# A change to a kernel

A Trainium2 kernel in raw Bass. Each change is traced through the code before it is run; then its result is given, and at the end why.

## The inputs

From the reference program:

~~~python
D_MODEL = 1024
BATCH = 1
SEQ = 512
DEPTH = 2
GRID_W = 64
EPS = 1e-6
A_HEADS = 8
A_KV_HEADS = 2
A_HEAD_DIM = 64
A_GROUP = A_HEADS // A_KV_HEADS
A_BLOCK = 128
ROPE_THETA = 10000.0
ROPE_FREQS = A_HEAD_DIM // 4
DN_HEADS = 8
DN_DK = 64
DN_DV = 64
DN_CONV_W = 5
DN_CHUNK = 64
D_FF = 2816
FFN_CONV_W = 3
N_BRANCH = 2
A_Q = A_HEADS * A_HEAD_DIM
A_KV = A_KV_HEADS * A_HEAD_DIM
DN_QK = DN_HEADS * DN_DK
DN_V = DN_HEADS * DN_DV
SPLIT_SIZES = (A_Q, A_KV, A_KV, DN_QK, DN_QK, DN_V, 2 * DN_HEADS, 2 * DN_HEADS, DN_V, N_BRANCH * D_MODEL)
N_IN = A_Q + 2 * A_KV + 2 * DN_QK + 2 * DN_V + 4 * DN_HEADS + N_BRANCH * D_MODEL
HEAD_DIM = 64
Q_BLOCK = 128
NSA_HEADS = 8
NSA_KV_GROUPS = 2
NSA_CMP_LEN = 32
NSA_CMP_STRIDE = 16
NSA_CMP_HIDDEN = 128
NSA_SEL_LEN = 64
NSA_SEL_TOPK = 16
NSA_WINDOW = 512
FORCE_SCORE = 1e9
NSA_WIDTH = NSA_HEADS * HEAD_DIM
NSA_KV_WIDTH = NSA_KV_GROUPS * HEAD_DIM
FOX_HEADS = 8
FOX_WIDTH = FOX_HEADS * HEAD_DIM
MEM_LEN = 256
MEM_HEADS = 4
def setup_inputs(seed=0):
    out = dict(first_inputs(seed))
    for name, value in second_inputs(seed + 1).items():
        if name != "x":
            out[name + "_2"] = value
    return out
def setup_inputs(seed=0):
    import zlib
    import numpy as np
    out = dict(_drawn_inputs(seed))
    spreads = {}
    factors = {'q_norm_g': 8.0,
     'k_norm_g': 8.0,
     'norm_g_2': 4.244,
     'mem_norm_g_2': 8.0,
     'nsa_q_norm_2': 8.0,
     'nsa_k_norm_2': 8.0,
     'cmp_pe_k_2': 8.0,
     'cmp_pe_v_2': 5.955,
     'fox_q_norm_2': 8.0,
     'fox_k_norm_2': 8.0,
     'mem_q_norm_2': 8.0,
     'mem_k_norm_2': 8.0}
    for name, (base, spread) in spreads.items():
        noise = np.random.default_rng([zlib.crc32(name.encode()), seed]).standard_normal(out[name].shape)
        drawn = base * np.exp(spread * noise) if base else spread * noise
        out[name] = jnp.asarray(drawn.astype(out[name].dtype))
    for name, factor in factors.items():
        out[name] = (out[name] * factor).astype(out[name].dtype)
    return out
~~~

## The kernel

This version passes the check below. Parts that the changes do not touch are left out, as marked.

~~~python
import numpy as np
import concourse.bass as bass
from concourse import mybir
from contextlib import ExitStack
import itertools
F32 = mybir.dt.float32
F32R = mybir.dt.float32r
BF16 = mybir.dt.bfloat16
ALU = mybir.AluOpType
ACT = mybir.ActivationFunctionType
X_AX = mybir.AxisListType.X
T = 512
# ... lines 13 to 26 left out
C2 = {"norm": 0, "mem": 8, "qn": 16, "kn": 17, "fq": 20, "fk": 21, "mq": 22, "mk": 23, "pek": 24, "pev": 56}
C2_N = 88
K_ID, K_ONE, K_BO, K_PB, K_TU, K_TL = range(6)
# ... lines 30 to 38 left out
def constants():
# ... lines 40 to 44 left out
    z[:, K_ONE] = 1.0
# ... lines 46 to 93 left out
    for which, span in enumerate(SPANS):
# ... lines 95 to 109 left out
    def up(self, step, by=1):
        assert step not in self.behind, step
        self.value += by
        self.behind[step] = self.value
        return self.sem, by
# ... lines 115 to 120 left out
    def wait_ge(self, signal, value):
        if self.passed.get(id(signal), 0) < value:
            self.passed[id(signal)] = value
            self.e.wait_ge(signal.sem, value)
# ... lines 125 to 127 left out
        self.order, self.number, self.bank, self.tmp, self.marks = [], {}, {}, {}, {}
# ... lines 129 to 136 left out
class Program:
    def __init__(self, e, k, m, d):
        self.e, self.k, self.m, self.d = e, k, m, d
        self.w, self.used, self.made, self.slots = Waits(e), 0, 0, []
    def up(self, name, *step):
        return self.k.named(name).up(step)
    def landed(self, name, *step):
        return self.k.named(name).up(step, 16)
    def at(self, name, *step):
        s = self.k.named(name)
        return s, 1 if self.k.counting else s.known[step]
# ... lines 148 to 152 left out
    def take(self, key):
        buffer, free = self.slots.pop(0)
        self.after(free)
        (self.k.bank if isinstance(self, Tensor) else self.k.tmp)[key] = buffer
        return buffer
# ... lines 158 to 170 left out
    def give(self, key, *free):
        buffer = (self.k.bank if isinstance(self, Tensor) else self.k.tmp)[key]
        self.slots.append((buffer, free))
    def bank(self, key):
        return self.k.bank.get(key, self.m.ps[0][:, :]) if self.k.counting else self.k.bank[key]
    def tmp(self, key):
        return self.k.tmp.get(key, self.m.tmp6[:, 0, :]) if self.k.counting else self.k.tmp[key]
# ... lines 178 to 183 left out
    def const(self, c):
        return self.m.cst[:, c, :] if c < K_N0 else self.m.csta[:, c - K_N0, :]
    def behind(self, mark):
        while self.made < min(self.k.marks.get(mark, 0) + AHEAD, len(self.k.order)):
            self.one_ahead()
    def one_ahead(self):
        self.halves(self.made)
        self.made += 1
    def ahead(self, key, more=AHEAD):
        upto = min(self.k.number[key] + 1 + more, len(self.k.order))
        while self.made < upto:
# ... lines 195 to 201 left out
        for _ in fill:
# ... lines 203 to 206 left out
        for _ in fill:
# ... lines 208 to 241 left out
    for _ in main:
# ... lines 243 to 246 left out
def lanes(attentions, memory, hidden, compressed, *gates):
    rest = abreast(itertools.chain(hidden, compressed), memory, itertools.chain(*gates))
    beside(paced(itertools.chain(*attentions), 2, 1), rest, 1, 1)
    for _ in rest:
        pass
def plugged(steps, plug, turns):
    for n, _ in enumerate(steps):
# ... lines 254 to 256 left out
def delayed(steps, n):
    for _ in range(n):
        yield
    yield from steps
def overlapped(items):
    rest = []
    for head, tail in items:
        for _ in head:
# ... lines 265 to 267 left out
    yield from abreast(*rest)
def spread(steps, n):
    for _ in steps:
        yield
        for _ in range(n - 1):
# ... lines 273 to 275 left out
    for _ in steps:
# ... lines 277 to 287 left out
class Memory:
    def __init__(self, nc, ctx):
# ... lines 290 to 299 left out
        self.tmp6 = sb("tmp", [128, 7, T])
# ... lines 301 to 341 left out
        self.mkT, self.mv = sb("mkT", [128, 4, 256]), sb("mv", [128, 2, T])
        self.bE, self.bPT = sb("E2", [128, 6, T]), sb("PT2", [128, 2, T])
        self.bk, self.bv = sb("k2", [128, 4, T]), sb("v2", [128, 4, T])
        self.sg, self.otok = sb("sg", [128, 4, T]), sb("otok2", [128, 4, T])
        self.g24, self.coef, self.hid = sb("g24", [128, 4, 32]), sb("coef", [128, 8]), sb("hid", [128, 62])
        self.lf = self.otok[:, 0, 0:160].rearrange("p (i n) -> p i n", i=4)
        self.rows, self.inv = sb("rows", [128, 8, 2]), sb("inv", [128, 8, 2])
        self.kcT, self.kcb, self.cw2 = sb("kcT", [128, 31]), sb("kcb", [128, 2, 32]), sb("cw2", [128, 2, 64])
        self.crow, self.rc = sb("crow", [128, T], F32R), sb("rc", [128, 2, 16])
        self.tri = sb("tri", [128, T])
        self.vc, self.cE, self.cPT, self.cR = sb("vc", [128, 2, 128]), sb("cE", [128, T]), sb("cPT", [128, T]), sb("cR", [128, T])
        self.psum = ctx.enter_context(nc.psum_tensor("psum", [128, 8, 512], F32))
        self.ps = [self.psum[:, i, :] for i in range(8)]
# ... lines 355 to 360 stand in the diff
        self.cs = [self.tmp6[:, i, :] for i in (3, 4, 5)]
class Attn:
    def __init__(self, q, k, v, klen, causal, row, E, PT, made, base, tile, dv=64, clear=(), each=None, lag=2):
        self.q, self.k, self.v, self.klen, self.causal, self.row = q, k, v, klen, causal, row
        self.clear, self.each = clear, each
        self.E, self.PT, self.made, self.base, self.tile, self.dv = E, PT, made, base, tile, dv
        self.np, self.first, self.lag = 256 // dv, min(tile, 4), lag
        self.units = [(i, p) for i in range(4) for p in range(self.np)]
    def o(self, bank, p, e):
        n = p if self.dv == 64 else 2 * p + e
# ... lines 371 to 389 left out
def mem_attn(m, l):
    return Attn(lambda p, e, i: m.bq[:, 2 * p + e, tile(i)], lambda p, e, n: m.mkT[:, 2 * p + e, 0:n],
                lambda p, e, c: m.mv[:, c, tile(2 * p + e)], lambda i: 256, False, None, m.bE, m.bPT,
                [("vec_qk", (("B", l), "mq", 3), "out"), ("act_attn", ("B", l), "mv", 1)], 48, 16, 128)
class Tensor(Program):
    def mm(self, out, left, right, first, last):
        return self.e.matmul(out, left, right, start=first, stop=last, skip_group_check=True)
# ... lines 397 to 404 left out
    def lin(self, key, src, kt, hi, lo, made, n=T, amid=None):
        whi, wlo = self.weights(key, src, kt)
        ps = self.take(key)
        for k in range(kt):
            if k == 5 and amid is not None:
                amid()
            self.after(made(k))
# ... lines 412 to 415 left out
    def lin_steps(self, key, src, kt, hi, lo, made, per, free=None):
        whi, wlo = self.weights(key, src, kt)
        n = self.used - 1
        ps = self.take(key)
        for k in range(kt):
            self.after(made(k))
# ... lines 422 to 430 left out
    def lin_wide(self, key, src, hi, lo, made, nt):
        banks = [self.take((key, i)) for i in range(nt)]
        for t in range(4):
            whi, wlo = self.weights((key, "w", t), src[t], 2, 512)
            self.after(made(7))
# ... lines 436 to 447 left out
        ps = self.take((key, "T"))
# ... lines 449 to 451 left out
    def lin_narrow(self, key, src, kt, hi, lo, made, w):
        whi, wlo = self.weights(key, src, kt, w)
        ps = self.take(key)
        for k in range(kt):
            self.after(made(k))
# ... lines 457 to 462 left out
        ps = self.take((key, "T"))
# ... lines 464 to 468 left out
    def turn4(self, ps, src):
        for i in range(4):
            last = self.e.transpose(ps[:, i * 128:(i + 1) * 128], src[:, i * 128:(i + 1) * 128], self.m.cst[:, K_ID, :])
        return last
    def eight(self, ps, left, right, crossed=False):
        for b in range(8):
            for a in range(2):
                last = self.one(ps, left, right, a, b, crossed)
        return last
    def one(self, ps, left, right, a, b, crossed):
# ... lines 479 to 493 stand in the diff
        self.w.wait_ge(*self.at("vec_raw", tag, "acc", 6))
        self.mm(ps, self.const(K_ONE), self.m.rr[:, 1, :], True, False)
        self.w.wait_ge(*self.at("act_raw", tag, "sq", 7))
        self.mm(ps, self.const(K_ONE), self.tmp((tag, "sq", 7)), False, True).then_inc(*self.up("pe_sum", tag))
        self.give((tag, "sum"), ("act_norm", tag, "ln"))
    def normed(self, tag):
        return lambda c: [("vec_norm", tag, "lo", c)]
    def unscaled(self, tag):
        return lambda c: [("vec_raw", tag, "lo", c)]
    def sum_of(self, key, ones, n):
        b1 = self.take((key, "b1"))
        self.w.wait_ge(*self.at("act_qk", key, "sq"))
        self.mm(b1[:, 0:n], self.const(ones), self.tmp((key, "s"))[:, 0:n], True, True).then_inc(*self.up("pe_sum", key))
        self.give((key, "b1"), ("act_qk", key, "ln"))
    def qk(self, key, ones, n=T):
        self.give(key, ("act_qk", key, "sq"))
        self.sum_of(key, ones, n)
    def attention(self, tag, f):
        units, m, lag = f.units, self.m, f.lag
        def score(u):
# ... lines 514 to 516 left out
            self.after(f.made)
# ... lines 518 to 575 left out
    def to_features(self, tag, i, tok, made, free):
        ps = self.take((tag, "F", i))
        self.w.wait_ge(*self.at(*made))
# ... lines 579 to 587 left out
    def layer1(self, l):
# ... lines 589 to 607 left out
        for _ in behind(first, rest, 8, LAG):
# ... lines 609 to 613 left out
        def branch(name, c, gate, w, made, a):
# ... lines 615 to 617 left out
            self.lin((l, name, c), d[w][l, c], 4, a[:, 0], a[:, 1], made)
# ... lines 619 to 652 left out
    def scalars(self, l, hi, lo, ht):
        m, sc = self.m, self.m.sc
        key = (l, "bd")
        yield from self.lin_narrow(key, self.d["wbd"][l], 8, hi, lo, ht, 32)
        self.give((key, "T"), ("vec_dn", key, "bd1"))
        for _ in range(6):
            yield
        ps = self.take((key, "cum"))
        self.w.wait_ge(*self.at("vec_dn", key, "g"))
        self.w.wait_ge(*self.at("dma_csta"))
        for r in range(2):
            self.mm(ps[:, 32 * r:32 * r + 32], self.const(K_TU + r), sc["g"][:, 8 * r:8 * r + 8, :], True, True)
        self.mm(ps[:, 64:128], self.const(K_BO), sc["g"][:, :, :], True, True).then_inc(*self.up("pe_dn", key, "cum"))
# ... lines 666 to 668 left out
        ps = self.take((key, "tot"))
        for a in range(2):
            for e in range(2):
                last = self.mm(ps[:, 32 * a:32 * a + 32].rearrange("p (n i) -> p n i", i=4), self.const(K_EA + 2 * a + e), sc["g"][:, e:16:2, :], e == 0, e == 1)
        last.then_inc(*self.up("pe_dn", key, "tot"))
        self.give((key, "tot"), ("act_dn", key, "egt"))
    def project_begin(self, key, hi, lo, ht):
        l, _, g, s3, j = key
        yield from self.lin_steps(key, self.d["w1"][l, 6 + 4 * s3 + 2 * g + j], 8, hi, lo, ht, 4)
# ... lines 678 to 680 left out
    def project_end(self, key):
        l, _, g, s3, j = key
# ... lines 683 to 692 left out
        self.w.wait_ge(*self.at("act_proj", key, "sq"))
        self.mm(b1, self.const(K_BO), self.tmp((key, "s")), True, True).then_inc(*self.up("pe_proj", key, "sum"))
        self.give((key, "b1"), ("act_proj", key, "ln"))
# ... lines 696 to 704 left out
    def unit(self, l, g, jp, r):
# ... lines 706 to 709 left out
        ps, pq = self.take((key, "g")), self.take((key, "gq"))
# ... lines 711 to 716 left out
        for i in range(4):
            for e in range(2):
                last = self.mm(pq[64 * e:64 * e + 64, i * 128:(i + 1) * 128], B(sc["g"][:, col + e, i:i + 1], 1, 64), self.const(K_TU + r), True, True)
# ... lines 720 to 737 left out
        ps = self.take((key, "AT"))
# ... lines 739 to 771 left out
        ps = self.take((key, "u"))
# ... lines 773 to 785 left out
    def units(self, l, g, r):
        for jp in range(2):
            yield from self.unit(l, g, jp, r)
# ... lines 789 to 851 left out
    def gates(self, l, hi, lo, ht):
        for c in range(4):
            key = (l, "z", c)
            yield from self.lin_steps(key, self.d["w1"][l, 18 + c], 8, hi, lo, ht, 2)
            self.give(key, ("vec_proj", key))
            yield
    def plug(self, l, hi, lo, ht):
        for name, c in PLUGGED:
            yield from self.lin_steps((l, name, "g", c), self.d["w1"][l, (30 if name == "d" else 22) + c], 8, hi, lo, ht, 4, ("act_mix", l, name, c))
    def early(self, l, hi, lo, ht):
        for c in range(4):
            key = (l, "a", "g", c)
            yield from self.lin_steps(key, self.d["w1"][l, 22 + c], 8, hi, lo, ht, 2)
            self.give(key, ("act_mix", l, "a", c))
            yield
    def layer2(self, l):
# ... lines 868 to 888 left out
        def silu_gate(s, c0, per=8):
            for c in range(4):
                key = (L, "s", s, c)
                yield from self.lin_steps(key, wt[l, c0 + c], 8, hi, lo, ht, per)
# ... lines 893 to 896 left out
        def merge_gates():
            for c in range(8):
                key = (L, "mg", 0, c)
                yield from self.lin_steps(key, wt[l, 38 + c], 8, hi, lo, ht, 4)
# ... lines 901 to 910 left out
        lanes([self.attention(L, nsa_attn(m, l, b)) for b in range(2)], self.memory(l),
# ... lines 912 to 914 left out
        for _ in behind(lambda c: self.lin(two(c), wt[l, 14 + c], 8, hi, lo, ht) if c < 8 else next(values),
                        lambda c: self.qk(two(c), K_BO) if c < 8 else None, 9):
            pass
        for _ in values:
# ... lines 919 to 921 left out
        for _ in behind(lambda c: self.lin((L, "mq", c), wt[l, 30 + c], 8, hi, lo, ht) if c < 4 else next(fill),
                        lambda c: self.qk((L, "mq", c), K_ONE) if c < 4 else None, 5):
            pass
        together(fill, self.attention(L, mem_attn(m, l)))
        for _ in merge(2, d["wbm"]):
# ... lines 927 to 932 left out
    def forgetting(self, l, hi, lo, ht):
        m = self.m
        key = (("B", l), "gf")
        yield from self.lin_narrow(key, self.d["wgf"][l], 8, hi, lo, ht, 32)
        self.give((key, "T"), ("act_dn", key, "g"), ("vec_dn", key, "y"))
        yield
        yield
        yield
        ps = self.take((key, "c"))
        step = m.step[:, :, :].rearrange("p a b -> p (a b)")
        self.w.wait_ge(*self.at("vec_dn", key, "lf2"))
        self.w.wait_ge(*self.at("dma_step"))
        for i in range(4):
            last = self.mm(ps[0:40, :], m.lf[:, i, :], step[:, 384 - 128 * i:896 - 128 * i], i == 0, i == 3)
        last.then_inc(*self.up("pe_dn", key, "c"))
        self.give((key, "c"), ("act_dn", key, "crow"), ("vec_dn", key, "crow"))
# ... lines 949 to 958 stand in the diff
                self.lin((L, "mk", c), self.d["wmem"][l, c], 8, m.hm[0], m.hm[1], ht, n=256)
            if c < 4:
                self.give((L, "mk", c), ("act_qk", (L, "mk", c), "sq"))
            if c in (2, 4):
                for n in (c - 2, c - 1):
                    self.sum_of((L, "mk", n), K_ONE, 256)
            yield
        yield
        yield from self.lin_wide((L, "mv"), self.d["wmv"][l], m.hm[0], m.hm[1], ht, 2)
    def hidden(self, l, hi, lo, ht):
# ... lines 969 to 971 left out
        for which in range(2):
# ... lines 973 to 975 left out
            yield from self.lin_steps(key, self.d["w2"][l, 4 + which], 8, hi, lo, ht, 4)
            self.give(key, ("act_qk", key, "kk" if which else "xg"))
            if which == 0:
                b2 = self.take((key, "b2"))
                self.w.wait_ge(*self.at("act_qk", key, "xg"))
                self.mm(b2, self.const(K_PB), self.tmp((key, "xg")), True, True).then_inc(*self.up("pe_sum", key, "swap"))
# ... lines 982 to 1013 left out
    def compressed(self, l):
# ... lines 1015 to 1017 left out
        for i in range(4):
# ... lines 1019 to 1043 left out
            self.give((L, "cO", i), ("vec_cmp", L, "added", i))
            yield
class Scalar(Program):
    def f(self, out, src, func, **kw):
        if func == ACT.Ln:
            self.logs()
        elif func == ACT.Tanh:
            self.has_ln = False
        return self.e.activation(out, src, func, **kw)
    def halves(self, n):
        src, kt, w = self.k.order[n]
        self.w.wait_ge(*self.at(f"dma_w{n % TILES}", n))
        self.f(self.m.half[n % TILES][0][:, 0:kt * w], self.m.stage[:, n % TILES, 0:kt * w], ACT.Copy).then_inc(*self.up("hi", n))
    def logs(self):
        if not self.has_ln:
            self.e.preload_act_table_set("natural_log_exp_and_others")
            self.has_ln = True
    def narrow(self, key, w, made=None):
        self.ahead(key)
        s = self.take((key, "s"))
# ... lines 1064 to 1077 stand in the diff
        self.w.wait_ge(*self.at("dma_par", n, "row"))
        def square(c):
            s = self.take((tag, "sq", c))
            self.f(s, m.x[:, c, :], ACT.Square).then_inc(*self.up("act_raw", tag, "sq", c))
            self.give((tag, "sq", c), ("vec_raw", tag, "acc", max(c, 1)) if c < 7 else ("pe_sum", tag))
        for c in range(8):
            self.w.wait_ge(*self.at(*made(c)))
            self.f(m.raw[:, 0, c], m.x[:, c, :], ACT.Copy, scale=m.pcol[n % 2][:, col + c:col + c + 1]).then_inc(*self.up("act_raw", tag, "hi", c))
            if tag != "in":
                square(c)
# ... lines 1088 to 1100 left out
    def root(self, tag):
        m = self.m
        r = self.k.tmp[tag, "r"] = m.rr[:, 0, :]
        self.w.wait_ge(*self.at("pe_sum", tag))
        self.f(r, self.bank((tag, "sum")), ACT.Ln, scale=1.0 / 1024, bias=m.eps[:, :]).then_inc(*self.up("act_norm", tag, "ln"))
        self.w.wait_ge(*self.at("act_norm", tag, "ln"))
        self.f(r, r, ACT.Exp, scale=-0.5).then_inc(*self.up("act_norm", tag, "r"))
    def uppers(self, tag, hi, n=2):
        for c in range(8):
            self.w.wait_ge(*self.at("vec_norm", tag, "s", c))
            self.f(hi[:, c], self.tmp((tag, "s", c)), ACT.Copy).then_inc(*self.up("act_norm", tag, "hi", c))
            if c % n == n - 1:
                yield
    def norm(self, tag, hi, n=T):
# ... lines 1115 to 1121 stand in the diff
        self.f(r[:, 0:n], r[:, 0:n], ACT.Exp, scale=-0.5).then_inc(*self.up("act_norm", tag, "r"))
        yield
        for c in range(8):
            self.w.wait_ge(*self.at("vec_norm", tag, "s", c))
            self.f(hi[:, c, 0:n], self.tmp((tag, "s", c))[:, 0:n], ACT.Copy).then_inc(*self.up("act_norm", tag, "hi", c))
            if c % 2:
                yield
    def qk(self, key, made, gcol, dim, last, n=T, amid=None):
        self.qk_begin(key, made, gcol, n)
        if amid is not None:
            next(amid, None)
        self.qk_end(key, dim, last, n)
    def qk_begin(self, key, made, gcol, n=T):
        ps = self.bank(key)[:, 0:n]
        xg, s = self.take((key, "xg")), self.take((key, "s"))
        self.w.wait_ge(*made)
        self.f(xg[:, 0:n], ps, ACT.Copy, scale=self.pcol[:, gcol:gcol + 1]).then_inc(*self.up("act_qk", key, "xg"))
        self.f(s[:, 0:n], ps, ACT.Square).then_inc(*self.up("act_qk", key, "sq"))
    def qk_end(self, key, dim, last, n=T):
        m, s = self.m, self.tmp((key, "s"))
        self.logs()
        self.w.wait_ge(*self.at("pe_sum", key))
        self.f(s[:, 0:n], self.bank((key, "b1"))[:, 0:n], ACT.Ln, scale=1.0 / dim, bias=m.eps[:, :]).then_inc(*self.up("act_qk", key, "ln"))
        self.w.wait_ge(*self.at("act_qk", key, "ln"))
# ... lines 1146 to 1148 left out
    def turned(self, key, to, made=None):
        self.turned_begin(key, made)
        self.turned_end(key, to)
    def turned_begin(self, key, made=None):
        s = self.take((key, "s"))
        self.w.wait_ge(*(made or self.prod(key)))
# ... lines 1155 to 1211 left out
        for n, _ in enumerate(self.raw("in")):
# ... lines 1213 to 1218 left out
    def layer1(self, l):
# ... lines 1220 to 1248 left out
        for _ in behind(first, rest, 8, LAG):
# ... lines 1250 to 1257 left out
        for i in range(4):
            sq = self.take((l, "osq", i))
            self.f(sq, m.o[:, i, :], ACT.Square).then_inc(*self.up("act_mix", l, "osq", i))
# ... lines 1261 to 1287 left out
        for n, _ in enumerate(self.uppers(("ffn", l), hi)):
# ... lines 1289 to 1331 left out
        for _ in range(6):
# ... lines 1333 to 1342 left out
        l, _, g, s3, j = key
# ... lines 1344 to 1352 left out
    def project_end(self, key):
        m = self.m
        l, _, g, s3, j = key
# ... lines 1356 to 1367 left out
        self.f(s, m.zs[g][:, s3, j, :], ACT.Square).then_inc(*self.up("act_proj", key, "sq"))
        self.logs()
        yield
        self.w.wait_ge(*self.at("pe_proj", key, "sum"))
        self.f(s, self.bank((key, "b1")), ACT.Ln, scale=0.25, bias=m.eps[:, :]).then_inc(*self.up("act_proj", key, "ln"))
        self.w.wait_ge(*self.at("act_proj", key, "ln"))
# ... lines 1374 to 1407 left out
        to = m.u[:, r, :, :].rearrange("p i (j e d) -> p j e i d", j=2, e=2)[:, jp]
        self.f(to, self.bank((key, "u")).rearrange("p (e i d) -> p e i d", e=2, i=4), ACT.Copy).then_inc(*self.up("act_unit", key, "u"))
        self.w.wait_ge(*self.at("pe_unit", key, "w"))
        to = m.wT[:, r, jp, :].rearrange("p (i a n) -> p a i n", a=2, n=64)[:, 0]
        self.f(to, self.bank((key, "w", 0))[:, 0:256].rearrange("p (i n) -> p i n", i=4), ACT.Copy).then_inc(*self.up("act_unit", key, "w"))
        yield
    def units(self, l, g, r):
        for jp in range(2):
            yield from self.unit(l, g, jp, r)
# ... lines 1417 to 1477 left out
    def layer2(self, l):
# ... lines 1479 to 1512 left out
        lanes([self.attention(L, nsa_attn(m, l, b)) for b in range(2)], self.memory(l),
# ... lines 1514 to 1520 left out
        for _ in behind(lambda c: self.ahead((L, ("fq", "fk")[c // 4], c % 4)) if c < 8 else next(values),
                        lambda c: rest2(c) if c < 8 else None, 9):
            pass
        for _ in values:
# ... lines 1525 to 1529 left out
        for _ in behind(lambda c: self.ahead((L, "mq", c) if c < 4 else (L, "mg", 1, 0)),
                        lambda c: self.qk((L, "mq", c), self.prod((L, "mq", c)), C2["mq"], 128, "out") if c < 4 else next(fill), 5):
# ... lines 1532 to 1535 left out
        for _ in self.merge(l, 2):
# ... lines 1537 to 1560 left out
        self.f(lv, lv, ACT.Ln, bias=m.one[:, :]).then_inc(*self.up("act_dn", key, 2))
        yield
        yield
        yield
        ps = self.bank((key, "c"))
        tm = self.take((key, "tm"))
        self.w.wait_ge(*self.at("pe_dn", key, "c"))
        self.w.wait_ge(*self.at("vec_dn", key, "cz"))
        self.f(m.crow[0:8, :], ps[0:8, :], ACT.Copy, scale=-1.0).then_inc(*self.up("act_dn", key, "crow0"))
        self.f(tm[32:40, :].bitcast(F32R), ps[32:40, :], ACT.Copy, scale=-1.0).then_inc(*self.up("act_dn", key, "crow"))
        self.give((key, "tm"), ("vec_dn", key, "crow"))
# ... lines 1572 to 1579 stand in the diff
                    key, s = (L, "mk", n), self.tmp((L, "mk", n))[:, 256:512]
                    self.logs()
                    self.w.wait_ge(*self.at("pe_sum", key))
                    self.f(s, self.bank((key, "b1"))[:, 0:256], ACT.Ln, scale=1.0 / 128, bias=m.eps[:, :]).then_inc(*self.up("act_qk", key, "ln"))
            elif c in (3, 5):
                for n in (c - 3, c - 2):
                    key, s = (L, "mk", n), self.tmp((L, "mk", n))[:, 256:512]
                    self.w.wait_ge(*self.at("act_qk", key, "ln"))
                    self.f(s, s, ACT.Exp, scale=-0.5).then_inc(*self.up("act_qk", key, "r"))
                    self.give(key, ("vec_qk", key, "out"))
            if c < 4:
                key = (L, "mk", c)
                self.ahead(key)
                both = self.take(key)
                self.k.tmp[key, "xg"], self.k.tmp[key, "s"] = both[:, 0:256], both[:, 256:512]
                ps = self.bank(key)[:, 0:256]
                self.w.wait_ge(*self.prod(key))
                self.f(both[:, 0:256], ps, ACT.Copy, scale=self.pcol[:, C2["mk"]:C2["mk"] + 1]).then_inc(*self.up("act_qk", key, "xg"))
                self.f(both[:, 256:512], ps, ACT.Square).then_inc(*self.up("act_qk", key, "sq"))
            yield
        yield from self.wide((L, "mv"), m.mv, 2)
# ... lines 1601 to 1603 left out
        for which in range(2):
# ... lines 1605 to 1680 left out
    def finish(self, l, b):
        m = self.m
        L = ("B", l)
        self.w.wait_ge(*self.prod((L, "m", b - 1, 7) if b else ((L, "mv"), "w", 3)))
# ... lines 1685 to 1687 left out
class Vector(Program):
    def tt(self, out, a, b, op):
        return self.e.tensor_tensor(out, a, b, op)
# ... lines 1691 to 1697 left out
    def raw(self, tag, c):
        m = self.m
        n, col, made = self.raws(tag)
# ... lines 1701 to 1705 left out
    def total(self, tag, c):
        acc = self.m.rr[:, 1, :]
        self.w.wait_ge(*self.at("act_raw", tag, "sq", c))
        if c > 1:
            self.w.wait_ge(*self.at("vec_raw", tag, "acc", c - 1))
        self.tt(acc, acc if c > 1 else self.tmp((tag, "sq", 0)), self.tmp((tag, "sq", c)), ALU.add).then_inc(*self.up("vec_raw", tag, "acc", c))
    def scaled_in_place(self, key, tag, rows=128):
        ps = self.bank(key)[0:rows, :]
        self.w.wait_ge(*self.at("act_norm", tag, "r"))
        self.w.wait_ge(*self.prod(key))
        self.tt(ps, ps, self.m.rr[0:rows, 0, :], ALU.mult).then_inc(*self.up("vec_scaled", key))
    def norm(self, tag, x, made, gcol, hi, lo, n=T):
        for c in range(0, 8, 2):
            for c in (c, c + 1):
                s = self.take((tag, "s", c))
                self.w.wait_ge(*made(c))
                self.w.wait_ge(*self.at("act_norm", tag, "r"))
                self.stt(s[:, 0:n], x[c], self.pcol[:, gcol + c:gcol + c + 1], self.tmp((tag, "r"))[:, 0:n], ALU.mult, ALU.mult).then_inc(*self.up("vec_norm", tag, "s", c))
                self.give((tag, "s", c), ("act_norm", tag, "hi", c), ("vec_norm", tag, "lo", c))
            for c in (c - 1, c):
                s = self.tmp((tag, "s", c))
                self.w.wait_ge(*self.at("act_norm", tag, "hi", c))
                self.tt(lo[:, c, 0:n], s[:, 0:n], hi[:, c, 0:n].bitcast(F32), ALU.subtract).then_inc(*self.up("vec_norm", tag, "lo", c))
            yield
    def normal(self, tag):
        n, col, made = self.raws(tag)
        return self.norm(tag, [self.m.x[:, c, :] for c in range(8)], lambda c: self.at(*made(c)), col, *self.m.mixh)
    def qk(self, key, dst, scale, turned, n=T):
        m = self.m
        xg, s = self.tmp((key, "xg"))[:, 0:n], self.tmp((key, "s"))[:, 0:n]
        if turned is not None:
# ... lines 1737 to 1741 left out
            self.tt(u, u, xg, ALU.add).then_inc(*self.up("vec_qk", key, "t3"))
# ... lines 1743 to 1746 left out
    def attention(self, tag, f, out):
        m, lag = self.m, f.lag
        for u in range(len(f.units) + lag + 2):
            if lag > 1 and 1 <= u < len(f.units) + 1:
                self.row_inverse(tag, f.base + u - 1)
            if u < len(f.units):
                n = f.klen(f.units[u][0])
                self.w.wait_ge(*self.at("pe_score", tag, f.base + u))
                for e in range(2):
# ... lines 1756 to 1759 left out
                    if f.causal:
                        self.w.wait_ge(*self.at("dma_tri"))
                        self.e.tensor_tensor_reduce(out=s, in0=s, in1=m.tri[:, T - n:T], scale=-1.0, scalar=-NEG, op0=ALU.add, op1=ALU.min, accum_out=top).then_inc(*self.up("vec_attn", tag, "max", U))
# ... lines 1763 to 1775 left out
                self.e.tensor_copy(f.PT[:, 0, 0:n], self.bank((tag, "T", 2 * G))[:, 0:n]).then_inc(*self.up("vec_attn", tag, "c", 2 * G))
# ... lines 1777 to 1783 left out
        I, n = f.tile + i, 2 * f.np
# ... lines 1785 to 1809 left out
    def layer1(self, l):
# ... lines 1811 to 1833 left out
        for _ in behind(first, rest, 8, LAG):
# ... lines 1835 to 1844 left out
        for i in range(4):
            self.w.wait_ge(*self.at("act_mix", l, "osq", i))
            self.e.tensor_reduce(m.rs4[:, i, :], h8(self.tmp((l, "osq", i))), X_AX, ALU.add).then_inc(*self.up("vec_mix", l, "ss", i))
        def branch_a():
            for c in ORDER_A:
# ... lines 1850 to 1854 left out
                self.stt(m.mix[:, c, :], self.tmp((l, "a", c, "gate")), 1.0, self.bank((l, "a", c)), ALU.add, ALU.mult).then_inc(*self.up("vec_mix", l, "a", c))
# ... lines 1856 to 1860 left out
        for c in range(8):
# ... lines 1862 to 1865 left out
            self.stt(g, g, 1.0, self.bank((l, "d", c)), ALU.add, ALU.mult).then_inc(*self.up("vec_mix", l, "d", c))
            self.w.wait_ge(*self.at("vec_mix", l, "d", c))
            self.tt(m.mix[:, c, :], m.mix[:, c, :], g, ALU.add).then_inc(*self.up("vec_mix", l, "mix", c))
# ... lines 1869 to 1873 left out
        for c in range(8):
            self.ahead((l, "o", c))
            self.w.wait_ge(*self.prod((l, "o", c)))
            self.stt(m.x[:, c, :], self.bank((l, "o", c)), 0.5, m.x[:, c, :], ALU.mult, ALU.add).then_inc(*self.up("vec_x", l, "mix", c))
            self.raw(("ffn", l), c)
        self.ahead((l, "up", 0, 0))
        for n, _ in enumerate(self.normal(("ffn", l))):
            self.ahead((l, "up", (n + 1) // 2, (n + 1) % 2))
        for n, (f0, nf) in enumerate(FGROUPS):
            for f in range(f0, f0 + nf):
                yg, yv, s = (m.ys[:, 3 * (f % 2) + i, :] for i in range(3))
                for half, y in enumerate((yg, yv)):
# ... lines 1886 to 1891 left out
                    self.stt(y[:, 1:T], ps[:, 0:T - 1], self.pcol[:, col:col + 1], y[:, 1:T], ALU.mult, ALU.add).then_inc(*self.up("vec_ffn", l, f, half, "conv0"))
                    self.w.wait_ge(*self.at("vec_ffn", l, f, half, "conv0"))
                    self.stt(y[:, 0:T - 1], ps[:, 1:T], self.pcol[:, col + 2:col + 3], y[:, 0:T - 1], ALU.mult, ALU.add).then_inc(*self.up("vec_ffn", l, f, half, "conv"))
                self.w.wait_ge(*self.at("act_ffn", l, f, "t"))
                self.stt(s, s, 1.0, yg, ALU.add, ALU.mult).then_inc(*self.up("vec_ffn", l, f, "silu"))
# ... lines 1897 to 1900 left out
            for c in range(8):
                self.ahead((l, "dn", n, c))
                self.w.wait_ge(*self.prod((l, "dn", n, c)))
                self.stt(m.x[:, c, :], self.bank((l, "dn", n, c)), 0.5, m.x[:, c, :], ALU.mult, ALU.add).then_inc(*self.up("vec_x", l, "ffn", n, c))
                if n == 2:
                    self.raw(("two", 0) if l else ("mix", 1), c)
    def scalars(self, l):
# ... lines 1908 to 1915 left out
        self.tt(sc["bd1"][:, :, :], pv[:, 16:32], over(self.prow[:, 16:32]), ALU.add).then_inc(*self.up("vec_dn", key, "bd1"))
# ... lines 1917 to 1920 left out
        self.stt(sc["t"][:, :, :], sc["bd1"][:, :, :], 0.0, sc["t"][:, :, :], ALU.max, ALU.add).then_inc(*self.up("vec_dn", key, "sp"))
# ... lines 1922 to 1925 left out
        for _ in range(5):
# ... lines 1927 to 1932 left out
        self.tt(sc["bgc"][:, :, :], sc["lnb"][:, :, :], sc["gc"][:, :, :], ALU.add).then_inc(*self.up("vec_dn", key, "bgc0"))
# ... lines 1934 to 1936 left out
    def project_begin(self, key):
        l, _, g, s3, j = key
# ... lines 1939 to 1942 left out
        ps, y = self.bank(key), self.tmp((key, "y"))
        self.w.wait_ge(*self.at("act_proj", key, "y"))
        for k, (o0, o1, i0, i1) in ((0, (2, T, 0, T - 2)), (1, (1, T, 0, T - 1)), (3, (0, T - 1, 1, T)), (4, (0, T - 2, 2, T))):
            if k > 0:
                self.w.wait_ge(*self.at("vec_proj", key, "y", 1 if k == 3 else k - 1))
            self.stt(y[:, o0:o1], ps[:, i0:i1], self.pcol[:, col + k:col + k + 1], y[:, o0:o1], ALU.mult, ALU.add).then_inc(*self.up("vec_proj", key, "y", k))
# ... lines 1949 to 1951 left out
    def project_end(self, key):
        l, _, g, s3, j = key
# ... lines 1954 to 1956 left out
        self.stt(dst, s, 1.0, y, ALU.add, ALU.mult).then_inc(*self.up("vec_proj", key, "silu"))
# ... lines 1958 to 2021 left out
        to = m.wT[:, r, jp, :].rearrange("p (i a n) -> p a i n", a=2, n=64)[:, 1]
        self.e.tensor_copy(to, self.bank((key, "w", 1))[:, 0:256].rearrange("p (i n) -> p i n", i=4)).then_inc(*self.up("vec_unit", key, "w"))
        yield
    def units(self, l, g, r):
        for jp in range(2):
            yield from self.unit(l, g, jp, r)
    def chain(self, l, g):
# ... lines 2029 to 2035 left out
        for s in range(8):
# ... lines 2037 to 2043 left out
            for r in range(2 if s < 7 else 0):
# ... lines 2045 to 2050 left out
                self.tt(m.S[:, r, :, 0:64], m.S[:, r, :, 64:128], two(m.psum[:, banks[r], 128:256]), ALU.add).then_inc(*self.up("vec_chain", key, "S", s, r))
            if s >= 4:
                for r in range(2):
# ... lines 2054 to 2058 left out
                    self.tt(to, to, each(m.psum[pr, banks[2]:banks[2] + 2, 0:128]), ALU.add).then_inc(*self.up("vec_chain", key, "o", s, r))
            yield
    def gates(self, l):
        for c in range(4):
# ... lines 2063 to 2067 left out
            self.stt(self.m.zs[0][:, c // 2, c % 2, :], self.tmp((key, "s")), 1.0, self.bank(key), ALU.add, ALU.mult).then_inc(*self.up("vec_proj", key))
# ... lines 2069 to 2098 left out
    def layer2(self, l):
# ... lines 2100 to 2130 left out
        def nsa(b):
            f = nsa_attn(m, l, b)
            def out(i):
                I = f.tile + i
                acc, o = m.otok[:, :, tile(i)], v4(self.bank((L, "O", I)))
# ... lines 2136 to 2139 left out
                self.w.wait_ge(*self.at("vec_cmp", L, "added", i))
                self.tt(acc, acc, o, ALU.add).then_inc(*self.up("vec_attn", L, "o", I))
            return self.attention(L, f, out)
        lanes([nsa(0), nsa(1)], self.memory(l), self.hidden(l), self.compressed(l), silu, self.merge_gates(l))
# ... lines 2144 to 2147 left out
        for _ in behind(lambda c: self.ahead((L, ("fq", "fk")[c // 4], c % 4) if c < 8 else ((L, "fv"), "w", 0)),
                        lambda c: rest2(c) if c < 8 else None, 9):
# ... lines 2150 to 2152 left out
        def plain(f, b):
            def out(i):
                self.w.wait_ge(*self.at("vec_feat", L, b, "f", 3))
                self.w.wait_ge(*self.at("pe_pv", L, f.base + f.np * i + f.np - 1))
                self.e.tensor_copy(m.otok[:, :, tile(i)], v4(self.bank((L, "O", f.tile + i)))).then_inc(*self.up("vec_attn", L, "o", f.tile + i))
# ... lines 2158 to 2162 left out
        for _ in behind(lambda c: self.ahead((L, "mq", c) if c < 4 else (L, "mg", 1, 0)),
                        lambda c: self.qk((L, "mq", c), m.bq[:, c, :], 128.0 ** -0.5, None) if c < 4 else next(fill), 5):
# ... lines 2165 to 2171 left out
        for c, _ in enumerate(self.merge(l, 2)):
# ... lines 2173 to 2177 left out
        for c in range(8):
            self.ahead((L, "o", c))
            self.w.wait_ge(*self.prod((L, "o", c)))
            self.stt(m.x[:, c, :], self.bank((L, "o", c)), 0.25, m.x[:, c, :], ALU.mult, ALU.add).then_inc(*self.up("vec_x", ("two", l), c))
            if l == 0:
                self.raw(("two", 1), c)
    def forgetting(self, l):
# ... lines 2185 to 2191 left out
        self.e.tensor_scalar(m.g24[:, :, 0:24], m.g24[:, :, 0:24], 1.0, 0.5, ALU.add, ALU.mult).then_inc(*self.up("vec_dn", key, "gg"))
        y, lv = m.g24[:, :, 24:32], m.lf[:, :, 0:8]
        self.tt(y, pg[:, :, 24:32], B(self.prow[:, None, 0:8], 1, 4), ALU.add).then_inc(*self.up("vec_dn", key, "y"))
# ... lines 2195 to 2198 left out
        self.w.wait_ge(*self.at("vec_dn", key, "lf1"))
        self.e.tensor_copy(m.lf[:, :, 32:40], lv).then_inc(*self.up("vec_dn", key, "lf2"))
        yield
        yield
        self.e.memset(m.crow[:, :].bitcast(F32), 0.0).then_inc(*self.up("vec_dn", key, "cz"))
        self.w.wait_ge(*self.at("act_dn", key, "crow"))
        self.stt(m.crow[32:40, :], self.bank((key, "c"))[32:40, :], -1.0, self.tmp((key, "tm"))[32:40, :], ALU.mult, ALU.subtract).then_inc(*self.up("vec_dn", key, "crow"))
    def memory(self, l):
        m = self.m
        L = ("B", l)
# ... lines 2209 to 2214 stand in the diff
                    self.qk((L, "mk", n), m.mkT[:, n, :], 1.0, None, n=256)
            if c < 4:
                self.ahead((L, "mk", c))
            yield
        for t in range(4):
            self.ahead(((L, "mv"), "w", t))
            yield
    def hidden(self, l):
        m = self.m
        L = ("B", l)
# ... lines 2225 to 2228 left out
        for which in range(2):
# ... lines 2230 to 2238 left out
            if which == 0:
                u, xg = self.take((key, "u")), self.tmp((key, "xg"))
                self.w.wait_ge(*self.at("pe_sum", key, "swap"))
# ... lines 2242 to 2244 left out
                self.tt(kk, u, xg, ALU.add).then_inc(*self.up("vec_qk", key, "out"))
# ... lines 2246 to 2249 left out
            for g in range(2):
                src = slice(64 * g, 64 * g + 64)
                for half in range(2):
                    col = B(self.pcol[src, None, pe + 16 * half:pe + 16 * half + 16], 1, 31)
                    to = (K2[:, g, :] if half == g else cross)[src, 0:496]
                    self.tt(blocks(to), blocks(kk[src, 16 * half:16 * half + 496]), col, ALU.add).then_inc(*self.up("vec_cmp", key, "pe", g, half))
# ... lines 2256 to 2259 left out
            self.stt(s[:, 64:126], s[:, 0:62], 1.0, self.bank((key, "h"))[:, 0:62], ALU.add, ALU.mult).then_inc(*self.up("vec_cmp", key, "hh"))
# ... lines 2261 to 2264 left out
    def compressed(self, l):
# ... lines 2266 to 2269 left out
        for i in range(4):
# ... lines 2271 to 2279 left out
            self.e.tensor_reduce(mx[:, 0:8], v3(E), X_AX, ALU.add).then_inc(*self.up("vec_cmp", L, "sum", i))
            self.w.wait_ge(*self.at("vec_cmp", L, "sum", i))
# ... lines 2282 to 2293 left out
            acc, o = m.otok[:, :, tile(i)], v4(self.bank((L, "cO", i)))
            self.w.wait_ge(*self.at("pe_cmp", L, "O", i))
            self.w.wait_ge(*self.at("vec_attn", L, "o", 4 + i))
            self.tt(acc, acc, o, ALU.add).then_inc(*self.up("vec_cmp", L, "added", i))
            yield
    def silu_gate(self, l, s):
        L = ("B", l)
        for c in range(4):
# ... lines 2302 to 2306 left out
            self.stt(self.m.sg[:, c, :], self.tmp((key, "t")), 1.0, self.bank(key), ALU.add, ALU.mult).then_inc(*self.up("vec_sg", L, s, c))
# ... lines 2308 to 2313 left out
    def merge(self, l, b):
        m = self.m
        L = ("B", l)
        for c in range(8):
# ... lines 2318 to 2323 left out
            if b == 0:
                self.stt(m.U[:, c, :], m.U[:, c, :], 1.0, ps, ALU.add, ALU.mult).then_inc(*self.up("vec_mg", L, 0, c))
            else:
                g = self.tmp(((L, "mg", b, c), "g"))
                self.stt(g, g, 1.0, ps, ALU.add, ALU.mult).then_inc(*self.up("vec_mg", L, b, c, "t"))
                self.w.wait_ge(*self.at("vec_mg", L, b, c, "t"))
                self.tt(m.U[:, c, :], m.U[:, c, :], g, ALU.add).then_inc(*self.up("vec_mg", L, b, c))
            yield
    def finish(self, l, b):
        m = self.m
        L = ("B", l)
        for c in range(4):
# ... lines 2336 to 2338 left out
            self.tt(f, m.otok[:, c, :], m.sg[:, c, :], ALU.mult).then_inc(*self.up("vec_feat", L, b, "f", c))
# ... lines 2340 to 2342 left out
class Pool(Program):
    def tt(self, out, a, b, op):
        return self.e.tensor_tensor(out, a, b, op)
    def run(self):
        m = self.m
        self.slots = [(b, ()) for b in m.cs]
        self.last = None
        for l in range(2):
            self.w.wait_ge(*self.at("vec_qk", (l, "q", ORDER_Q[4]), "out"))
            self.w.wait_ge(*self.at("dma_spill", l))
            self.w.wait_ge(*self.at("dma_csta"))
            for g in range(2):
# ... lines 2355 to 2364 stand in the diff
            G, n = f.base + u, f.klen(i)
            for e in range(2):
                U = 2 * G + e
                E, inv = f.e(U)[:, 0:n], m.inv[:, G % 8, e:e + 1]
                self.w.wait_ge(*self.at("act_attn", tag, "e", U))
                self.w.wait_ge(*self.at("vec_attn", tag, "inv", G))
                if gate is None:
                    self.e.tensor_scalar(E, E, inv, None, ALU.mult).then_inc(*self.up("pool_attn", tag, "e", U))
                else:
                    self.e.tensor_scalar(E, E, inv, gate(i, 2 * p + e), ALU.mult, ALU.mult).then_inc(*self.up("pool_attn", tag, "e", U))
# ... lines 2375 to 2397 left out
        self.last = "pool_unit", key, "X1", 1
# ... lines 2399 to 2417 left out
    def units(self, l, g, r):
        for jp in range(2):
            yield from self.unit(l, g, jp, r)
# ... lines 2421 to 2429 left out
        self.last = "pool_chain", key, 6, 1
class Sync(Program):
# ... lines 2432 to 2456 left out
        key, n, to = turned
# ... lines 2458 to 2486 left out
    def layer2(self, l):
# ... lines 2488 to 2499 left out
        for which in range(2):
            key = (L, "c", which)
            if which == 0:
                for n, turned in enumerate(self.turning(L)):
                    self.ahead(turned[0], 4)
                    self.turn(turned, SPANS[1], self.turning(L)[n - 4][0] if n >= 4 else None)
                    if n == 3:
                        self.e.dma_start(m.mkT[:, :, :], d["memT"][:, 0:4, :]).then_inc(*self.landed("dma_mem", l, 0))
                        self.e.dma_start(m.mv[:, :, :].rearrange("p a (b t) -> p (a b) t", b=2), d["memT"][:, 4:8, :]).then_inc(*self.landed("dma_mem", l))
# ... lines 2509 to 2596 left out
def kernel(**inputs):
    import concourse.bacc as _bacc
    from concourse.bass_utils import run_bass_kernel_spmd as _run
# ... lines 2600 to 2608 left out
~~~

## The check

Each version is built for the chip and then run in the instruction-level simulator with its race detector on. The run must end, and the outputs must be finite and agree with the reference within bounds. A version can fail by a data race, a semaphore race, a deadlock, NaN or inf, wrong values, a read of memory that it has not written, or a refusal by the build. The simulator fills memory that was never written with NaN and refuses most reads of bytes that still belong to an earlier tile. The race detector takes semaphore waits and drains, with what follows from them, as order. Queue order serves between TensorE's matmuls and transposes, except in the row-tile case below; on another engine it does not order a compute instruction's write after an earlier compute instruction's read, whatever the distance. It also counts as data races, when nothing orders them, two engines on one PSUM bank and 32-partition quadrant, reads included; two matmuls from different row tiles of one tiling mode into one bank and quadrant; and two Pool instructions in which different Q7 cores both read or both write the same 16 partitions, the cores being counted from each operand's start partition. A wait on an engine's compute instruction covers its earlier compute instructions. Most reads of SBUF or PSUM bytes last written under another tensor's name are refused, padding included.

## Change 1, to the kernel above

~~~diff
--- before.py
+++ after.py
@@ -355,6 +355,7 @@
         self.M2 = self.x[:, 0:4, :].rearrange("p (r j) t -> p r j t", r=2)
         self.mem = [self.mkT[:, c, :] for c in range(4)] + [self.mv[:, c // 2, 256 * (c % 2):256 * (c % 2) + 256] for c in range(4)]
         self.hm = [self.oR[:, i, :, :].rearrange("p a (b t) -> p (a b) t", b=2) for i in range(2)]
+        self.squares = self.otok[:, 1:4, :]
         self.cw = self.U[:, 4:8, :].rearrange("p a b -> p (a b)").rearrange("p (a b) -> p a b", a=16)
         self.mixh = [self.h[:, 0], self.h[:, 1]]
         self.slot = [[self.xb[:, 5 * n + i, :] for i in range(5)] for n in range(2)]
@@ -479,15 +480,6 @@
         pr, s = slice(64 * a, 64 * a + 64), slice(b * 64, (b + 1) * 64)
         to = slice(64 - 64 * a, 128 - 64 * a) if crossed else pr
         return self.mm(ps[to, s], left[pr, s], right[pr, s] if right is not None else self.m.cstm[pr, M_ID, :], True, True)
-    def squares(self, tag, n=T):
-        ps = self.take((tag, "sum"))
-        for c in range(8):
-            self.w.wait_ge(*self.at("act_sq", tag, c))
-            s = self.tmp((tag, "sq", c))
-            self.mm(ps[:, 0:n], self.const(K_ONE), s[:, 0:n], c == 0, c == 7).then_inc(*self.up("pe_sum", tag, c))
-            if c % 2:
-                yield
-        self.give((tag, "sum"), ("act_norm", tag, "ln"))
     def total(self, tag):
         ps = self.take((tag, "sum"))
         self.w.wait_ge(*self.at("dma_cst"))
@@ -949,10 +941,16 @@
     def memory(self, l):
         m = self.m
         L = ("B", l)
-        yield from self.squares(("mem", l), n=256)
+        for _ in range(3):
+            yield
+        ps = self.take((("mem", l), "sum"))
+        self.w.wait_ge(*self.at("pool_mem", l, "sum"))
+        for n in range(2):
+            last = self.mm(ps[:, 0:256], self.const(K_ONE), m.squares[:, 0, 256 * n:256 * n + 256], n == 0, n == 1)
+        last.then_inc(*self.up("pe_sum", ("mem", l)))
+        self.give((("mem", l), "sum"), ("act_norm", ("mem", l), "ln"))
         ht = self.normed(("mem", l))
-        yield
-        for _ in range(5):
+        for _ in range(21):
             yield
         for c in range(5):
             if c < 4:
@@ -1064,14 +1062,6 @@
         self.w.wait_ge(*(made or self.prod(key)))
         self.f(s[0:w, :], self.bank(key)[0:w, :], ACT.Copy).then_inc(*self.up("act_dn", key, "copy"))
         self.give((key, "s"), ("pe_dn", key, "T"))
-    def squares(self, tag, x, made, n):
-        for c in range(8):
-            s = self.take((tag, "sq", c))
-            self.w.wait_ge(*self.at(*made(c)))
-            self.f(s[:, 0:n], x[c], ACT.Square).then_inc(*self.up("act_sq", tag, c))
-            self.give((tag, "sq", c), ("pe_sum", tag, c))
-            if c % 2:
-                yield
     def raw(self, tag):
         m = self.m
         n, col, made = self.raws(tag)
@@ -1115,7 +1105,7 @@
         m = self.m
         r = self.k.tmp[tag, "r"] = m.cPT[:, :]
         self.logs()
-        self.w.wait_ge(*self.at("pe_sum", tag, 7))
+        self.w.wait_ge(*self.at("pe_sum", tag))
         self.f(r[:, 0:n], self.bank((tag, "sum"))[:, 0:n], ACT.Ln, scale=1.0 / 1024, bias=m.eps[:, :]).then_inc(*self.up("act_norm", tag, "ln"))
         yield
         self.w.wait_ge(*self.at("act_norm", tag, "ln"))
@@ -1572,8 +1562,11 @@
     def memory(self, l):
         m = self.m
         L = ("B", l)
-        yield from self.squares(("mem", l), m.mem, lambda c: ("dma_mem", l), n=256)
+        for _ in range(4):
+            yield
         yield from self.norm(("mem", l), m.hm[0], n=256)
+        for _ in range(14):
+            yield
         for c in range(6):
             if c in (2, 4):
                 for n in (c - 2, c - 1):
@@ -2209,6 +2202,8 @@
         for _ in range(6):
             yield
         yield from self.norm(("mem", l), m.mem, lambda c: self.at("dma_mem", l), C2["mem"], m.hm[0], m.hm[1], n=256)
+        for _ in range(14):
+            yield
         for c in range(6):
             if c in (3, 5):
                 for n in (c - 3, c - 2):
@@ -2355,10 +2350,24 @@
                 together(self.units(l, g, 0), delayed(self.units(l, g, 1), 2))
                 self.chain(l, g)
         for l in range(2):
+            self.memory(l)
             for b in range(2):
                 self.shares(("B", l), nsa_attn(m, l, b), lambda i, h: m.g24[:, i, 12 * (h % 2) + 3 * (h // 2) + 1 + b:12 * (h % 2) + 3 * (h // 2) + 2 + b])
             self.shares(("B", l), fox_attn(m, l))
             self.shares(("B", l), mem_attn(m, l))
+    def memory(self, l):
+        m = self.m
+        flat = lambda a: a.rearrange("p a b -> p (a b)")
+        sq, k, v = flat(m.squares[:, :, :]), flat(m.mkT[:, :, :]), flat(m.mv[:, :, :])
+        self.w.wait_ge(*self.at("dma_mem", l, 0))
+        self.tt(sq[:, 0:1024], k, k, ALU.mult).then_inc(*self.up("pool_mem", l, "k"))
+        self.w.wait_ge(*self.at("dma_mem", l))
+        for n in range(2):
+            self.tt(sq[:, 1024:1536], v[:, 512 * n:512 * n + 512], v[:, 512 * n:512 * n + 512], ALU.mult).then_inc(*self.up("pool_mem", l, "v", n))
+            self.w.wait_ge(*self.at("pool_mem", l, "v", n))
+            self.tt(sq[:, 0:512], sq[:, 0:512], sq[:, 1024:1536], ALU.add).then_inc(*self.up("pool_mem", l, "added", n))
+            self.w.wait_ge(*self.at("pool_mem", l, "added", n))
+        self.tt(sq[:, 0:512], sq[:, 0:512], sq[:, 512:1024], ALU.add).then_inc(*self.up("pool_mem", l, "sum"))
     def shares(self, tag, f, gate=None):
         m = self.m
         for u, (i, p) in enumerate(f.units):
~~~

### Trace

1. The hunks, in order.
   - `Memory`: `self.squares = self.otok[:, 1:4, :]`, a view of 3 x 512 floats; no new space.
   - `Tensor`: the generator `squares` (8 matmuls, waits on `act_sq`, increments `pe_sum` per chunk) goes.
   - `Tensor.memory`: 3 yields, one PSUM bank, a wait on `pool_mem`, two matmuls of 256 columns, one `pe_sum` increment, then 21 yields.
   - `Scalar`: the generator `squares` (8 `Square`, 8 temporaries) goes; `norm` waits on `pe_sum` without the index 7.
   - `Scalar.memory`: 4 yields replace the squares; 14 yields follow the norm.
   - `Vector.memory`: 14 yields follow the norm.
   - `Pool`: a new `memory(l)` before the shares; six `tensor_tensor` on `mkT`, `mv`, `squares`; semaphore `pool_mem`.

2. Operands on Pool. All are SBUF: `otok`, `mkT [128,4,256]` and `mv [128,2,T]`, each 1024 floats flat. The Trainium skill's GPSIMD page forbids only PSUM to this engine, and none is used. `sq` is 1536 floats. Slices 0:1024, 1024:1536, 512n:512n+512 all fit, and every operand starts at partition 0, so core k keeps its 16 partitions throughout.

3. Sum by hand, chunks c0..c7 of 256.
   - `k` gives sq[0:1024] = c0²,c1²,c2²,c3².
   - v0 gives sq[1024:1536] = c4²,c5²; added 0 makes sq[0:512] = c0²+c4², c1²+c5².
   - v1 gives c6²,c7²; added 1 adds them.
   - The last add takes sq[512:1024] = c2²,c3².
   - So sq[0:256] = c0+c2+c4+c6 and sq[256:512] = c1+c3+c5+c7, squared.
   - The matmuls read `m.squares[:, 0, 256 * n:256 * n + 256]`, which are just these two; `n == 0` starts and `n == 1` stops.
   - Ones times these, accumulated, is the old total; `scale=1.0 / 1024` still matches 8 x 128 rows.

4. Does Pool order itself? added 0 reads what `k` and v0 wrote, and it waits for v0, which covers the earlier `k`. v1 overwrites bytes that added 0 read: `wait_ge(*self.at("pool_mem", l, "added", n))` stands between. added 1 waits for v1; the sum waits for added 1. Each write after a read has its wait.

5. Semaphore names. `up("pe_sum", ("mem", l))` and `at("pe_sum", tag)` with tag `("mem", l)` form the same step. `act_sq` vanishes from both its printed ends. `pool_mem` is incremented by Pool alone. `up` asserts that each step is new: k, v0, added0, v1, added1, sum, per l. These are distinct.

6. Who wrote the inputs? `mkT` arrives by `landed("dma_mem", l, 0)` and Pool waits on it at 16; `mv` by `landed("dma_mem", l)`, also waited on. Can `mkT` be overwritten before Pool has read it? `Vector.memory` writes `m.mkT[:, n, :]` only after `mk` matmuls on `hm`, which need `act_norm`, which needs `pe_sum`, which needs `pool_mem` sum. The same chain guards `mv` against `self.wide((L, "mv"), m.mv, 2)`. Closed.

7. Earlier users of `otok`. `lf` is `otok[:, 0, 0:160]`, row 0; `squares` is rows 1 to 3, so they are disjoint. For l = 1, the layer-0 `finish` reads `otok`. Pool's first write waits for the layer-1 DMA, which Sync issues after `turn` for n = 0..3 of `self.turning(L)`. The body of `turn` is left out. The printed names suggest projected data of layer 1, hence work after layer 0's last use of `otok`. The DMA itself also overwrites `mkT`, so it must already come after layer 0's memory attention. No fault shows here.

8. Later users. NSA's `out(i)` writes `m.otok[:, :, tile(i)]`, all four rows, on Vector. Is that after Pool's write and after PE's read?
   - Pool: `self.memory(l)` precedes `shares`, unit 3's probabilities are scaled by Pool, and PV of unit 3 needs them. Pool's writes come first.
   - PE: the two matmuls are at the fourth step of `memory`. PV of unit 3 comes with lag 2, so not before about attention step 6. With `beside(..., 1, 1)` the fourth step of `rest` would come earlier, and a wait on PV would then cover the matmuls. The body of `paced` is left out.
   - There is a second path: Vector's own norm of `("mem", l)` waits on `act_norm` "r", which follows `pe_sum`. Vector reaches it at its seventh `memory` step, about when `out(0)` can first be issued.
   No printed line shows the read falling late.

9. Deadlock. PE waits on Pool; Pool waits only on DMA and its own work. Before, ACT waited on the same DMA and PE on ACT at the first step, so PE is now held later, not earlier. Pool's position in front of `shares` delays attention but closes no cycle, since `dma_mem` depends on Sync's earlier turns.

10. Step counts. Before the `mk` loop:
   - PE: old 4 + 1 + 5 = 10; new 3 + 21 = 24.
   - ACT: norm yields once after Ln, once after Exp, 4 times in the loop, so 4 + 6 = 10, plus 14 = 24.
   - Vector: 6 + 4 = 10, plus 14 = 24.
   The three move together, so their relative steps stay as before. The `mk` work now falls beside `compressed`.

11. Slots. The PSUM bank for the sum is taken and given within one PE step, where it used to be held for four; ACT drops eight temporaries. Both free resources early. The 14-step shift changes which takes overlap in the later steps: `both = self.take(key)` and the two `lin_wide` banks. Whether a pool empties there depends on omitted takes; no printed line shows it.

12. Buffer lifetimes. `r` is in `cPT`, written at ACT step 5 and read by Vector from its step 7, both unchanged, so its relation to `compressed` is kept. `hm` (in `oR`) lives about 14 steps longer; `lanes` drains `rest` before the next phase, and no printed line reuses `oR` inside it.

13. Weighing. The arithmetic, names, waits and step counts all close. The riskiest new access is the PE read of `squares` against the Vector write of `otok` in `out(0)`. It is closed by PE order before PV of unit 3, together with `self.w.wait_ge(*self.at("act_norm", tag, "r"))` on Vector. A late read there would be a data race, and a slot shortage from the shift is the lesser doubt. The forecast is a pass.

Verdict before the run: it passes the check (chance of passing: 69 in 100).

### Result

The version failed with a semaphore race.

~~~text
SemaphoreRace: Pool (I-1717) waits for semaphore $179 dma_mem >= 16, which can be met by SP (I-756) (incremented it to 16) and also by SP (I-757) (incremented it to 32): on hardware the wait may pass after either.
~~~

## Trying a fix

The message names Pool's wait for `dma_mem >= 16`. `Sync.layer2` issues two DMAs in a row with no wait between them: the load of `mkT` takes the count to 16 (I-756), the load of `mv` to 32 (I-757). Each adds its 16 in parts as its engines finish, and nothing orders the two, so a count of 16 may include parts of the second while `mkT` has not fully landed. Change 1 set this off with `self.at("dma_mem", l, 0)`; the other printed readers wait for `("dma_mem", l)`, which is 32. In the second layer the same line would ask for 48 out of 64. The first square can wait for both loads. Waiting for the full count supplies that in one place, without another semaphore, and makes Pool's later wait superfluous.

~~~diff
--- before.py
+++ after.py
@@ -2360,7 +2360,6 @@
         flat = lambda a: a.rearrange("p a b -> p (a b)")
         sq, k, v = flat(m.squares[:, :, :]), flat(m.mkT[:, :, :]), flat(m.mv[:, :, :])
-        self.w.wait_ge(*self.at("dma_mem", l, 0))
+        self.w.wait_ge(*self.at("dma_mem", l))
         self.tt(sq[:, 0:1024], k, k, ALU.mult).then_inc(*self.up("pool_mem", l, "k"))
-        self.w.wait_ge(*self.at("dma_mem", l))
         for n in range(2):
             self.tt(sq[:, 1024:1536], v[:, 512 * n:512 * n + 512], v[:, 512 * n:512 * n + 512], ALU.mult).then_inc(*self.up("pool_mem", l, "v", n))
~~~

Pool now waits for 32 and then 64, counts that need both loads of the layer, so no single load can meet the wait early. The next layer's loads overwrite `mkT` only after its last use, hence after the counted increments. No instruction, slot or cycle is added. What remains is what the first fault may have hidden: the matmul reads of `squares` against `out(0)`, and the 14-step shift of the slots. Both look ordered, so a pass is likelier. Chance of passing: 76 in 100.

The patched version passed the check.

The run confirms that waiting for both loads cures the fault; the patched version was not run on a chip. It gives up the overlap of Pool's `k` squares with the `mv` load. A semaphore of its own for the `mkT` load in `Sync.layer2` might keep that overlap, but was not tried. The forecast's "only after its last use" rests partly on left-out lines of `Sync`.

## Why change 1 failed

The Trainium skill's DMA page gives the rule: with two DMAs in flight on one semaphore, an intermediate count does not tell which of them has landed. Before the change, the removed ACT squares and Vector's norm waited for the final value of each layer.

A chip could compute wrong values too (not run): `k * k` may read `mkT` before all of it has landed, and the sum of squares would be wrong.

The trace in hindsight. Step 6 went wrong: "Pool waits on it at 16; `mv` by `landed("dma_mem", l)`, also waited on." It took the value 16 as meaning that the `mkT` load had landed, without asking which DMAs can produce 16. The two adjacent `dma_start` lines on one name showed the fault beforehand. So did the removed `lambda c: ("dma_mem", l)`, which asked for the final value even for the chunks in `mkT`.

Step 5 checked `pe_sum` and `pool_mem` but left out `dma_mem`, the one DMA signal on which Pool newly waits at an intermediate step.

Step 13 counted the waits among what closes, which repeated the error of step 6. It named the PE read of `squares` against `out(0)`, weighed in step 8, as the riskiest new access. The patched version keeps those lines and passed, so the check found no race there.

To carry over. When a change adds a wait for an intermediate count of a semaphore, list everything that raises that semaphore. With DMAs in flight on one semaphore, each increment that the wait does not count must be ordered after the wait, or after the increments that the wait counts. Otherwise the wait must count that increment too, or the two need separate semaphores.
